# A change to a kernel

A Trainium2 kernel in raw Bass. Each change is traced through the code before it is run; then its result is given, and at the end why.

## The inputs

From the reference program:

~~~python
D_MODEL = 1024
BATCH = 1
SEQ = 128
DEPTH = 2
DEC_BATCH = 1
DEC_SEQ = 1024
PAST_LEN = 128
GRID_W = 64
N_EVEN = (DEPTH + 1) // 2
N_ODD = DEPTH // 2
A_WIDTH = D_MODEL // 2
A_HEADS = 4
A_HEAD_DIM = A_WIDTH // A_HEADS
F_MIN = 1e-30
B_WIDTH = D_MODEL - A_WIDTH
HYENA_ORDER = 2
FILTER_EMB = 33
FILTER_HID = 64
SHORT_CONV = 3
DECAY_TARGET = 1e-2
FAST_DECAY = 0.3
SLOW_DECAY = 1.5
C_HEADS = 4
C_HEAD_DIM = D_MODEL // C_HEADS
ROPE_BASE = 10000.0
N_EXPERTS = 16
EXPERT_FF = 1408
CAP_FACTOR = 2
CHUNK = 64
LN_EPS = 1e-5
DN_ALPHA = (2 * DEPTH) ** 0.25
DN_BETA = (8 * DEPTH) ** -0.25
EVEN_IN = 5 * A_WIDTH + 3 * B_WIDTH
ODD_IN = 4 * D_MODEL
F32 = jnp.float32
kernel_name = 'hgrn2_hyena_retention_ecmoe_diffusion_step'
~~~

The reference program's inputs, by name, type and shape:

~~~text
x_prompt: float32 [1, 128, 1024]
x_sample: float32 [1, 1024, 1024]
state_hgrn: float32 [1, 1, 2, 4, 128, 128]
state_ret: float32 [1, 1, 2, 4, 256, 256]
c: float32 [1, 1024]
c_ctx: float32 [1024]
ada_w: float32 [2, 1024, 6144]
ada_b: float32 [2, 6144]
ln_g: float32 [2, 2, 1024]
ln_b: float32 [2, 2, 1024]
even_w_in: float32 [1, 1024, 4096]
even_w_out: float32 [1, 1024, 1024]
hgrn_lb: float32 [1, 2, 512]
hgrn_norm_w: float32 [1, 512]
hyena_conv_w: float32 [1, 3, 1536]
hyena_conv_b: float32 [1, 1536]
hyena_w1: float32 [1, 33, 64]
hyena_b1: float32 [1, 64]
hyena_w2: float32 [1, 64, 64]
hyena_b2: float32 [1, 64]
hyena_w3: float32 [1, 64, 2048]
hyena_freq: float32 [1, 2, 64]
hyena_bias: float32 [1, 2, 512]
odd_w_in: float32 [1, 1024, 4096]
odd_w_out: float32 [1, 1024, 1024]
ret_decay: float32 [1, 2, 4]
moe_router: float32 [2, 1024, 16]
moe_w1: float32 [2, 16, 1024, 1408]
moe_w3: float32 [2, 16, 1024, 1408]
moe_w2: float32 [2, 16, 1408, 1024]
~~~

## The kernel

This version passes the check below. Parts that the changes do not touch are left out, as marked.

~~~python
import math
from contextlib import ExitStack
import numpy as np
import concourse.bass as bass
from concourse import mybir
F32 = mybir.dt.float32
U32 = mybir.dt.uint32
BF16 = mybir.dt.bfloat16
ALU = mybir.AluOpType
ACT = mybir.ActivationFunctionType
AX = mybir.AxisListType
P = 128
D = 1024
KD = D // P
L_LAT, L_CTX = 1024, 128
# ... lines 16 to 117 left out
def build(nc, I, O):
    ctx = ExitStack()
    with ctx:
# ... lines 121 to 129 left out
        def next_block():
            taken.clear()
            return sem("stage_done"), sem("dve_seq"), sem("act_seq")
        WORDS = 53100
        arena = ctx.enter_context(nc.sbuf_tensor("arena", [P, WORDS], F32))
# ... lines 135 to 141 left out
        def at(off, *dims, parts=P):
            n = int(np.prod(dims))
# ... lines 144 to 162 left out
        stage_done, dve_seq, act_seq = next_block()
        n_stage = {}
        def stage_end(eng, name):
# ... lines 166 to 172 left out
        class Modulation:
# ... lines 174 to 230 left out
            def pe_columns(s, pe):
                pe.wait_ge(s.evac, 6)
                for i, kind in enumerate((0, 1, 3, 4)):
# ... lines 234 to 237 left out
            def columns(s, dve, ch):
# ... lines 239 to 246 left out
                dve.engine_nop().then_inc(s.colt, 1)
        class ModulationBeside(Modulation):
# ... lines 249 to 309 left out
                b, _ = s.buffer(m)
                if m > s.EARLY:
                    sp.wait_ge(s.half, 4 * (m - s.EARLY))
                elif m >= 2:
                    sp.wait_ge(s.used, m - 1 if m < s.EARLY else m)
                sp.dma_start(s.W[b], I["ada_w"][s.l, kh * 512:(kh + 1) * 512, q * D:(q + 1) * D]
                             .rearrange("(k p) n -> p k n", p=P)).then_inc(s.wl[b], 16)
            def rows_half(s, pe, m):
                q, kh = divmod(m, 2)
                b, count = s.buffer(m)
                if m == 0:
                    pe.wait_ge(s.cond, 1)
                pe.wait_ge(s.wl[b], 16 * count)
                for k in range(4):
                    for j in range(4):
                        i = pe.matmul(PS[32 * j:32 * j + 32, 7 if q == 1 else 5, 0:256], s.condp[:, 4 * kh + k, :],
                                      s.W[b][:, k, j * 256:(j + 1) * 256], start=kh == 0 and k == 0, stop=kh == 1 and k == 3)
                i.then_inc(s.used, 1)
            def zero_cond(s, dve):
                dve.memset(s.condp, 0.0).then_inc(s.cz, 1)
            def copy_cond(s, act):
                act.wait_ge(s.cz, 1)
                act.copy(s.condp[:, :, 0:2], condT.rearrange("p c k -> p k c")).then_inc(s.cond, 1)
            def add_bias(s, dve, q):
                if q == 0:
                    dve.wait_ge(s.bl, 16)
                dve.wait_ge(s.used, 2 * q + 2 if q < 2 else s.EARLY + q - 1)
                dve.tensor_tensor(s.row[:, q, :], PS[:, 7 if q == 1 else 5, 0:256], s.row[:, q, :], ALU.add).then_inc(s.evac, 1)
            def turn_columns(s, pe, b):
                pe.wait_ge(s.evac, 6)
                if b:
                    pe.wait_ge(s.colt, b)
                for i, kind in enumerate(((0, 1), (3, 4))[b]):
                    for h in range(2):
                        m = pe.transpose(PS[:, 5, (i * 2 + h) * P:(i * 2 + h) * P + P], s.row[:, kind, h * P:h * P + P], ident)
                m.then_inc(s.colf, 1)
            def take_columns(s, dve, ch, b):
                dve.wait_ge(s.colf, b + 1)
                for i in range(2):
                    ps = PS[:, 5, i * 256:i * 256 + 256].rearrange("p (h j w) -> p j h w", h=2, j=4)
                    m = dve.tensor_copy(modc[s.l][:, 2 * b + i, :, :].rearrange("p (j h) c -> p j h c", h=2), ps[:, :, :, 0:2])
                ch.link(m)
                v = modc[s.l][:, 2 * b + 1, :, :].rearrange("p a b -> p (a b)")
                ch.link(dve.tensor_scalar(v, v, 1.0, None, ALU.add))
                dve.engine_nop().then_inc(s.colt, 1)
        U_TURNS = {(12, 1, 1): (0, 1), (13, 0, 1): (2,), (13, 1, 1): (3,), (14, 0, 1): (4,), (14, 1, 1): (5,),
                   (15, 0, 0): (6,), (15, 0, 1): (7,), (15, 1, 0): (8,)}
        U_EVACS = {12: (0, 1, 2), 13: (3, 4), 14: (5, 6)}
        FOLDED, UP_DOWN, TAPS = 512 + L_CTX, (slice(0, 64), slice(64, P)), (0, 1, 2, 3, 4, 6, 5, 7)
        class Front:
            def __init__(s, mod, u, hgrn):
                s.mod, s.u, s.hgrn = mod, u, hgrn
                hgrn.front = s
                o = [24576]
                def take(n):
                    o[0] += n
                    return o[0] - n
                s.spec = at(16384, 4, 2, 8, P)
                s.dec = at(take(4096), 8, 512)
                taps, tapc = [take(4096)], take(1024)
                s.hst = [at(take(1024), 2, 512) for _ in range(2)]
                taps.append(take(4096))
                s.tap = [at(a, 2, 8, 256) for a in taps]
                s.hdn = at(take(FOLDED), FOLDED)
                s.w3 = at(take(2048), 2, 2, 512)
                x, y, z = take(TOK), take(TOK), take(TOK)
                s.z, s.arg, s.rnd = at(x, TOK, parts=33), at(y, FOLDED), at(z, FOLDED)
                s.prod = [at(x + b * 512, 2, 256) for b in range(2)]
                s.prodc = at(x, 2, 512)
                s.even = [at(y + b * 512, 512) for b in range(2)]
                s.even2 = [at(z + b * 512, 512) for b in range(2)]
                s.w1, s.w2 = at(take(64), 64, parts=33), at(take(64), 64)
                s.v4, s.c4 = at(take(64), 64, parts=4), at(take(4), 4)
                s.drow = at(take(1024), 2, 512, parts=1)
                s.specc, s.decc = at(take(256), 2, P), at(take(512), 512)
                hstc = take(1024)
                s.tapc, s.hstc = at(tapc, 2, 512), at(hstc, 2, 512)
                u.x = [at(9216 + t * D, D) for t in range(7)] + [at(tapc, D), at(hstc, D)]
                assert o[0] + 2048 <= FREE, o
                sm = lambda n: sem(f"fr_{n}")
# ... lines 390 to 395 stand in the diff
            def sync(s, sp):
                m = s.mod
                for dst, src in ((ident, I["ident"]), (s.v4[0:1, :], I["hyena_b1"][0:1, :]),
                                 (s.v4[1:2, :], I["hyena_b2"][0:1, :]), (s.v4[2:4, :], I["hyena_freq"][0]),
                                 (s.z, I["z"]), (s.w1, I["hyena_w1"][0]), (s.w2[0:64, :], I["hyena_w2"][0]),
                                 (s.w2[64:P, :], I["hyena_w2"][0])):
                    sp.dma_start(dst, src).then_inc(s.ld, 16)
                m.load_cond(sp)
                for half in UP_DOWN:
                    sp.dma_start(s.w3[half], I["hyena_w3"][0].rearrange("h (o d c) -> h o d c", o=2, d=2)).then_inc(s.w3l, 16)
                for dst, src in ((s.dec, I["decay_lat"]), (s.drow, I["hyena_bias"][0:1]),
                                 (s.decc, I["decay_ctx"]), (s.specc, I["spec_ctx"])):
                    sp.dma_start(dst, src).then_inc(s.dl, 16)
                for kt in (0, 2, 1, 3):
                    if kt == 1:
                        m.load(sp, 0)
                    sp.dma_start(s.spec[:, kt], I["spec_lat"][kt]).then_inc(s.spl[kt], 16)
                m.load_bias(sp)
                m.load(sp, 1)
                m.load(sp, 2)
                n = 0
                for r in range(4):
                    for kt in range(4):
                        if r == 0 and kt in (1, 3):
                            sp.wait_ge(s.se, n + 1)
                            o = kt // 2
                        n += 2 if r == 0 and kt == 0 else (2 if r == 0 else 1)
                        sp.wait_ge(s.se, n)
                        i = 4 * r + kt
                        if kt % 2 and i < 15:
                            s.store(sp, r, kt)
                        if r == 0 and kt in (1, 3):
                            for half in range(2):
                                sp.dma_start(specD[2 * (kt // 2) + half, 8],
                                             s.hstc[:, :, half * 256:half * 256 + 256]).then_inc(s.stc, 16)
                        if i in (1, 3, 5):
                            m.load(sp, 3 + i // 2)
                        if i == 9:
                            sp.wait_ge(m.full, 6)
                            sp.wait_ge(s.stc, 64)
                            s.u.load(sp)
                        if i == 10:
                            m.store(sp)
                        if i == 11:
                            sp.wait_ge(s.te, 32)
                            for j in range(5):
                                s.hgrn.weights(sp, 0, j)
            def store(s, sp, r, kt):
                for t in range(2):
                    sp.dma_start(specD[r, kt // 2 + 2 * t::4][0:2].rearrange("b p c n -> p b (c n)"),
                                 s.hst[t]).then_inc(s.st[t], 16)
            def store_last(s, sp):
                sp.wait_ge(s.se, s.step(3, 3) + 1)
                s.store(sp, 3, 3)
            def wait_stored(s, sp):
                for b in range(2):
                    sp.wait_ge(s.st[b], 16 * 8)
                sp.wait_ge(s.stc, 64)
                sp.wait_ge(s.mod.st, 64)
            def pe_taps(s, pe, r, i):
                n, o, cs = 8 * r + i, r // 2, slice(r % 2 * 256, r % 2 * 256 + 256)
                if n >= 2:
                    pe.wait_ge(s.te, n - 1)
                j, half = TAPS[i], UP_DOWN[i % 2]
                start, step = (j // 2 * 2, 4) if j < 4 else (j % 2 * 256 + 1, 2)
                pe.matmul(PS[:, n % 2, :], s.hdn[half, start:start + 127 * step + 1:step], s.w3[half, o, :, cs],
                          start=True, stop=True).then_inc(s.tf, 1)
            def pe(s, pe):
                m = s.mod
                pe.wait_ge(s.ld, 128)
                for half in UP_DOWN:
                    mm = pe.matmul(PS[half, 6, 0:4], s.v4, ident[0:4, 0:4], start=True, stop=True)
                mm.then_inc(s.full, 1)
                for layer in range(2):
                    if layer:
                        pe.wait_ge(s.hok, 2)
                    for n, w in enumerate((512, 128)):
                        for half in UP_DOWN:
                            if layer:
                                lhs, rhs = s.w2[half, :], s.hdn[half, n * 512:n * 512 + w]
                            else:
                                t0 = L_LAT if n else half.start * 8
                                lhs, rhs = s.w1, s.z[:, t0:t0 + w]
                            mm = pe.matmul(PS[half, 3 * layer + n, 0:w], lhs, rhs, start=True, stop=True)
                    mm.then_inc(s.full, 1)
                    if layer == 0:
                        m.pe_cond(pe)
                pe.wait_ge(s.hok, 3)
                pe.wait_ge(s.w3l, 32)
                for j in range(8):
                    s.pe_taps(pe, 0, j)
                m.rows(pe, 0)
                n = 0
                for r in range(4):
                    tap = s.tap[r % 2]
                    for kt in range(4):
                        if r == 0:
                            o = kt // 2
                            b = 2 + n % 2 * 2
                            if n >= 2:
                                pe.wait_ge(s.se, n - 1)
                            if kt % 2 == 0:
                                for d in range(2):
                                    mm = pe.matmul(PS[:, b + d, :], s.hdn[UP_DOWN[d], 512:FOLDED], s.w3[UP_DOWN[d], o, d, :],
                                                   start=True, stop=True)
                            else:
                                pe.wait_ge(s.se, n - 1)
                                pe.wait_ge(s.dl, 64)
                                for d in range(2):
                                    mm = pe.matmul(PS[:, b + d, :], s.specc[:, d, :], s.tapc[:, d, :], start=True, stop=True)
                            mm.then_inc(s.sf, 1)
                            n += 1
                        if r + 1 < 4:
                            for j in (2 * kt, 2 * kt + 1):
# ... lines 510 to 515 stand in the diff
                            if odd:
                                pe.wait_ge(s.spl[pair + 2], 16)
                        b = 2 + n % 2 * 2
                        if n >= 2:
                            pe.wait_ge(s.se, n - 1)
                        for q in range(2):
                            tile, j0, w = (pair + 2 * q, 4, 4) if odd else (pair, 2 * q, 2)
                            for d in range(2):
                                for j in range(w):
                                    mm = pe.matmul(PS[:, b + q, d * 256:d * 256 + 256], s.spec[:, tile, d, j0 + j, :],
                                                   tap[:, d, j0 + j, :], start=j == 0, stop=j == w - 1)
                                if q == 0 and d == 1 and odd:
                                    mm.then_inc(s.hf, 1)
                                if q == 1 and d == 1:
                                    mm.then_inc(s.sf, 1)
                                for turn in U_TURNS.get((4 * r + kt, q, d), ()):
                                    s.u.turn(pe, turn)
                        n += 1
                        if 4 * r + kt in (1, 3, 5, 7, 9):
                            m.rows(pe, 1 + (4 * r + kt) // 2)
                        if 4 * r + kt == 10:
                            m.pe_columns(pe)
            def act(s, act, ch):
                m = s.mod
                act.wait_ge(s.full, 1)
                act.copy(s.c4, PS[:, 6, 0:4]).then_inc(s.hok, 1)
                m.act_cond(act)
                for layer in range(2):
                    act.wait_ge(s.a1, layer + 1)
                    act.activation(s.hdn, s.arg, ACT.Sin).then_inc(s.hok, 1)
                act.wait_ge(s.hok, 3)
                for q in range(8):
                    n = s.step(q // 2, q % 2 * 2)
                    act.wait_ge(s.sf, n + 1)
                    if q >= 2:
                        act.wait_ge(s.se, s.step((q - 2) // 2, q % 2 * 2 + 1) + 1)
                    act.copy(s.even[q % 2], PS[:, 2 + n % 2 * 2, :]).then_inc(s.ev, 1)
                    if q == 6:
                        for turn in range(0, 5):
                            s.u.evac(act, turn, 0)
                for turn in range(5, 9):
                    s.u.evac(act, turn, 0)
            def step(s, r, kt):
                return 4 * r + 4 + kt if r else 2 * kt + 1
            def dve_taps(s, dve, ch, r, i):
                j = TAPS[i]
# ... lines 562 to 575 stand in the diff
                for layer in range(2):
                    dve.wait_ge(s.hok, layer + 1)
                    dve.wait_ge(s.full, layer + 2)
                    for n, w in enumerate((512, 128)):
                        mm = dve.tensor_scalar(s.arg[:, n * 512:n * 512 + w], PS[:, 3 * layer + n, 0:w],
                                               s.c4[:, layer:layer + 1], s.c4[:, 2 + layer:3 + layer], ALU.add, ALU.mult)
                    ch.link(mm)
                    ch.link(dve.tensor_scalar(s.rnd, s.arg, 1.0 / (2 * math.pi), None, ALU.mult))
                    ch.link(dve.tensor_scalar(s.rnd, s.rnd, BIG, None, ALU.add))
                    ch.link(dve.tensor_scalar(s.rnd, s.rnd, -BIG, None, ALU.add))
                    hi = 6.28125
                    ch.link(dve.scalar_tensor_tensor(s.arg, s.rnd, -hi, s.arg, ALU.mult, ALU.add))
                    ch.link(dve.scalar_tensor_tensor(s.arg, s.rnd, -(2 * math.pi - hi), s.arg, ALU.mult, ALU.add))
                    dve.tensor_scalar(s.arg, s.arg, 3.1415925, -3.1415925, ALU.min, ALU.max).then_inc(s.a1, 1)
                    if layer == 0:
                        dve.wait_ge(s.a1, 1)
                dve.wait_ge(s.dl, 64)
                dve.wait_ge(s.hok, 3)
                for j in range(8):
                    s.dve_taps(dve, ch, 0, j)
                m.add_bias(dve, 0)
                n = 0
                for r in range(4):
                    for kt in range(4):
                        if r == 0:
                            o = kt // 2
                            dve.wait_ge(s.sf, n + 1)
                            ps = PS[:, 2 + n % 2 * 2:4 + n % 2 * 2, :]
                            if kt % 2 == 0:
                                p = s.prodc
                                dec = s.decc.rearrange("p (d c) -> p d c", d=1).to_broadcast((P, 2, 512))
                                ch.link(dve.tensor_tensor(p, ps, dec, ALU.mult))
                                dve.memset(p[0:1, 1, :], 0.0)
                                ch.link(dve.tensor_tensor(p[0:1, 0, :], p[0:1, 0, :], s.drow[:, o, :], ALU.add))
                                dve.tensor_tensor(s.tapc[:, 0, :], p[:, 0, :], p[:, 1, :], ALU.add)
                                ch.link(dve.tensor_tensor(s.tapc[:, 1, :], p[:, 0, :], p[:, 1, :], ALU.subtract))
                            else:
                                if o:
                                    dve.wait_ge(s.stc, 32)
                                ch.link(dve.tensor_copy(s.hstc, ps))
                            dve.engine_nop().then_inc(s.se, 1)
                            n += 1
                        if r + 1 < 4:
                            for j in (2 * kt, 2 * kt + 1):
                                s.dve_taps(dve, ch, r + 1, j)
                        i, q = 4 * r + kt, 2 * r + kt // 2
                        even = (s.even[q % 2], s.even2[q % 2])
                        if kt % 2 == 0:
                            dve.wait_ge(s.sf, n + 1)
                            dve.wait_ge(s.ev, q + 1)
                            second = PS[:, 3 + n % 2 * 2, :]
                            ch.link(dve.tensor_tensor(even[1], even[0], second, ALU.subtract))
                            ch.link(dve.tensor_tensor(even[0], even[0], second, ALU.add))
                        else:
                            for t in range(2):
                                if t == 0:
                                    dve.wait_ge(s.hf, q + 1)
                                else:
                                    dve.wait_ge(s.sf, n + 1)
                                if q:
                                    dve.wait_ge(s.st[t], 16 * q)
                                odd = PS[:, 2 + t + n % 2 * 2, :]
                                dve.tensor_tensor(s.hst[t][:, 0, :], even[t], odd, ALU.add)
                                m_ = dve.tensor_tensor(s.hst[t][:, 1, :], even[t], odd, ALU.subtract)
                                if i == 15 and t == 0:
                                    for turn in range(7, 9):
                                        s.u.evac(dve, turn, 1)
                            ch.link(m_)
                        dve.engine_nop().then_inc(s.se, 1)
                        n += 1
                        if i in (1, 3, 5, 7, 9):
                            m.add_bias(dve, 1 + i // 2)
                        if i == 10:
                            m.columns(dve, ch)
                        for turn in U_EVACS.get(i, ()):
                            s.u.evac(dve, turn, 1)
        def modulate_tile(eng, out, psum, l, kind, k, lat, act):
            g = 0 if lat else 1
            sc, sh = modc[l][:, kind + 1, k, g:g + 1], modc[l][:, kind, k, g:g + 1]
            if act:
                return eng.activation(out, psum, ACT.Identity, bias=sh, scale=sc)
            return eng.tensor_scalar(out, psum, sc, sh, ALU.mult, ALU.add)
        class MixerInput:
            def __init__(s, uT, mod):
                s.uT, s.mod = uT, mod
                s.ld, s.full = sem("u_in"), sem("u_full")
                s.done = [sem("u_evac_act"), sem("u_evac_dve")]
            def load(s, sp):
                for t in (NL, *range(NL)):
                    sp.dma_start(s.x[t], rows_of(t, 0)).then_inc(s.ld, 16)
            def turn(s, pe, n):
                if n == 0:
                    pe.wait_ge(s.ld, 16 * NT)
                elif n == 1:
                    pe.wait_ge(s.mod.colt, 1)
                else:
                    for d in s.done:
                        pe.wait_ge(d, n - 1)
                for i in range(KD):
                    t, k = (i, n - 1) if n else (NL, i)
                    m = pe.transpose(PS[:, n % 2 * 6 + i // 4, i % 4 * P:i % 4 * P + P],
                                     s.x[t][:, k * P:(k + 1) * P], ident)
                m.then_inc(s.full, 1)
            def evac(s, eng, n, half):
                bank = n % 2 * 6 + half
                eng.wait_ge(s.full, n + 1)
                if n == 0:
                    if half == 0:
                        eng.wait_ge(s.mod.colt, 1)
                    for k in range(half * 4, half * 4 + 4):
                        m = modulate_tile(eng, s.uT[:, k, L_LAT:TOK], PS[:, bank, k % 4 * P:k % 4 * P + P], 0, 0, k,
                                          False, half == 0)
                else:
                    m = modulate_tile(eng, s.uT[:, n - 1, half * 512:half * 512 + 512], PS[:, bank, :], 0, 0, n - 1,
# ... lines 690 to 706 left out
        class Hgrn:
# ... lines 708 to 968 left out
            def dve(s, dve, ch):
                s.begin(dve, ch, 0)
                dve.wait_ge(s.cld, 32)
                for h in range(A_H):
# ... lines 973 to 978 left out
                    for l in range(7):
# ... lines 980 to 990 left out
                        if l == 0:
                            dve.engine_nop().then_inc(s.tfree, 1)
# ... lines 993 to 1023 left out
        class HyenaIn:
# ... lines 1025 to 1302 left out
            def pool(s, pool):
                for n in range(4):
                    s.weight_sums(pool, n)
        class HyenaSplit:
# ... lines 1307 to 1350 left out
            def sync(s, sp):
# ... lines 1352 to 1354 left out
                for r in range(1, 4):
                    for n, t in enumerate(s.PAIRS):
# ... lines 1357 to 1369 left out
            def pe_forward(s, pe, r, lo, hi):
                cs = slice(r % 2 * 256, r % 2 * 256 + 256)
                for f in range(lo, hi):
# ... lines 1373 to 1379 left out
                    for q in range(2):
# ... lines 1381 to 1385 left out
                        for a, ts in enumerate(steps):
# ... lines 1387 to 1400 left out
            def pe_inverse(s, pe, r, lo, hi):
                for j in range(lo, hi):
# ... lines 1403 to 1407 left out
                    for q in range(1 if j == 4 else 2):
                        out = PS[:, 6 + n % 2, q * 256:q * 256 + 256]
                        if j < 2:
                            for i, t in enumerate(s.PAIRS):
# ... lines 1412 to 1429 left out
            def pe_out(s, pe, half, ct):
# ... lines 1431 to 1440 left out
                for q in range(2):
                    for i, t in enumerate(s.PAIRS):
# ... lines 1443 to 1554 left out
            def dve_ctx(s, dve, ch, r, last):
# ... lines 1556 to 1566 left out
                dve.engine_nop().then_inc(s.cx, 1)
                dve.tensor_tensor(G[:, 0, :], A[:, 0, :], B[:, 0, :], ALU.subtract)
                ch.link(dve.tensor_tensor(G[:, 1, :], A[:, 1, :], B[:, 1, :], ALU.add))
                dve.engine_nop().then_inc(s.cx, 1)
            def dve_inverse(s, dve, ch, r, j, last=None):
# ... lines 1572 to 1592 left out
                dve.engine_nop().then_inc(s.ye, 1)
            def dve_out(s, dve, ch, n):
# ... lines 1595 to 1606 left out
                dve.engine_nop().then_inc(s.oe, 1)
# ... lines 1608 to 1634 left out
            def pool(s, pool):
                for r in range(4):
                    GA, GC, GB = s.GA[r % 2], s.GC[r % 2], s.GB[r % 2]
                    if r >= 2:
                        pool.wait_ge(s.yf, 5 * (r - 1))
                    for i, t in enumerate(s.PAIRS):
                        n = 4 * r + i
                        R, B = s.R[n % 2], s.pb[n % 2]
                        pool.wait_ge(s.bv, n + 1)
                        if n >= 2:
                            pool.wait_ge(s.gev, n - 1)
                        pool.tensor_tensor(R[:, :, 1, :], B[:, :, 0, :], B[:, :, 1, :], ALU.subtract).then_inc(s.pq, 1)
                        pool.wait_ge(s.qv, n + 1)
                        pool.wait_ge(s.pq, n + 1)
                        pool.tensor_tensor(GA[:, t], R[:, 0], R[:, 1], ALU.subtract).then_inc(s.ga, 1)
                        if i % 2 == 0 and n:
                            pool.wait_ge(s.g4, n)
                        pool.tensor_tensor(s.ge[i % 2], R[:, 0], R[:, 1], ALU.add).then_inc(s.gev, 1)
                        if i % 2:
                            pool.wait_ge(s.gev, n + 1)
                            pool.tensor_tensor(GC[:, i // 2], s.ge[0], s.ge[1], ALU.add).then_inc(s.g4, 1)
                            pool.tensor_tensor(GB[:, i // 2], s.ge[0], s.ge[1], ALU.subtract).then_inc(s.g4, 1)
# ... lines 1657 to 1660 left out
        class Tail:
# ... lines 1662 to 1711 left out
            def sync(s, sp):
# ... lines 1713 to 1720 left out
                for i, n in enumerate(("ln_g", "ln_b")):
# ... lines 1722 to 1750 left out
            def pool(s, pool):
                pool.wait_ge(s.lns, 1)
                for i in range(NL):
                    s.residual(pool, i)
                s.merge(pool)
# ... lines 1756 to 1765 left out
            def merge(s, pool):
# ... lines 1767 to 1804 left out
                for i, h in enumerate((64, 32, 16, 8, 4, 2, 1)):
# ... lines 1806 to 1963 left out
            def dve_half(s, dve, ch, i, n):
# ... lines 1965 to 1968 left out
                dve.engine_nop().then_inc(s.ge, 1)
# ... lines 1970 to 1994 left out
            def dve_aff(s, dve, ch, i):
# ... lines 1996 to 1998 left out
                dve.engine_nop().then_inc(s.ae, 1)
            def dve_low(s, dve, ch):
                dve.wait_ge(s.af, 1)
                ch.link(dve.tensor_copy(s.low, PS[0:LOW, 7, 0:256]))
                dve.engine_nop().then_inc(s.ae, 1)
# ... lines 2004 to 2012 left out
            def dve(s, dve, ch):
# ... lines 2014 to 2028 left out
                dve.engine_nop().then_inc(s.cok, 1)
                first, last = s.low, s.affT[:, HALF:L_LAT]
                done = 0
                for i in range(NT):
                    if i:
                        ch.link(s.dve_half(dve, ch, i, 0))
                    if i and i < NT:
                        dve.wait_ge(s.tf, i)
                        dve.engine_nop().then_inc(s.ud, 1)
# ... lines 2038 to 2044 left out
                    if i == NT - 1:
                        ch.link(dve.tensor_copy(s.pos[0], s.ind[0]))
                        dve.engine_nop().then_inc(s.lo, 1)
# ... lines 2048 to 2061 left out
                dve.engine_nop().then_inc(s.ud, 1)
# ... lines 2063 to 2069 left out
                for b, v in enumerate((s.posc, s.valc)):
# ... lines 2071 to 2077 left out
                dve.engine_nop().then_inc(s.hk, 1)
# ... lines 2079 to 2081 left out
                dve.engine_nop().then_inc(s.hk, 1)
# ... lines 2083 to 2090 left out
                dve.engine_nop().then_inc(s.ch, 1)
# ... lines 2092 to 2094 left out
        class Experts:
# ... lines 2096 to 2153 left out
            def pool(s, pool):
                s.gather(pool, 0)
                for e in range(E_N):
                    if e + 1 < E_N:
                        if e:
                            pool.wait_ge(s.xt, e)
                        s.gather(pool, e + 1)
                    pool.wait_ge(s.te, 2 * e + 2)
                    if e:
                        pool.wait_ge(s.sc, 16 * e)
                    pool.indirect_dma_start(yD, bass.IndirectOffsetOnAxis(s.idx[:, e:e + 1], 0), s.out, None,
                                            compute_op=ALU.add).then_inc(s.sc, 16)
# ... lines 2166 to 2341 left out
        class MoeEnd:
# ... lines 2343 to 2424 left out
            def pool(s, pool):
                for i in range(NT - 1):
                    o = s.o[i]
                    if i in s.ON_POOL:
                        pool.wait_ge(s.na, i + 1)
                        pool.tensor_tensor(o, o, s.ln[:, 0, :], ALU.mult).then_inc(s.pg, 1)
                        pool.wait_ge(s.pg, s.ON_POOL.index(i) + 1)
                    else:
                        pool.wait_ge(s.mg, s.gains(i + 1))
                    pool.tensor_tensor(o, o, s.ln[:, 1, :], ALU.add).then_inc(s.done, 1)
# ... lines 2435 to 2437 left out
        class LayerInput:
# ... lines 2439 to 2462 left out
            def sync_rows(s, sp):
                for i, n in enumerate(("ln_g", "ln_b")):
# ... lines 2465 to 2475 left out
            def pool(s, pool):
                pool.wait_ge(s.ll, 32)
                for i in range(NT):
                    pool.wait_ge(s.na, i + 1)
                    if i >= 2:
                        pool.wait_ge(s.hs[i % 2], 16 * (i // 2))
                    pool.tensor_tensor(s.out[i % 2], s.x[i % 6], s.ln[:, 0, :], ALU.mult).then_inc(s.hm, 1)
                    pool.wait_ge(s.hm, i + 1)
                    pool.tensor_tensor(s.out[i % 2], s.out[i % 2], s.ln[:, 1, :], ALU.add).then_inc(s.ho, 1)
# ... lines 2485 to 2521 left out
            def fold(s, dve, ch):
# ... lines 2523 to 2527 left out
                dve.engine_nop().then_inc(s.cok, 1)
        class Retention:
# ... lines 2530 to 2612 left out
            def sync(s, sp):
# ... lines 2614 to 2629 left out
                for h in range(C_H):
# ... lines 2631 to 2634 left out
                    for i, d in enumerate((1, 0)):
# ... lines 2636 to 2668 left out
            def pool(s, pool):
                s.feed.pool(pool)
                s.key_sums(pool, 0)
                s.query_decays(pool, 0)
                for h in range(1, C_H):
                    pool.wait_ge(s.of, NT * h - 1)
                    s.key_sums(pool, h)
                    s.gate_sums(pool, h)
# ... lines 2677 to 2774 left out
            def pe_keys(s, pe, h):
# ... lines 2776 to 2780 left out
                for j, W in enumerate((W1, W2)):
# ... lines 2782 to 2819 left out
            def late_gates(s, pe):
                for i, t in enumerate(LATE):
# ... lines 2822 to 2999 left out
            def act_late(s, act):
                for i, t in enumerate(LATE):
# ... lines 3002 to 3037 left out
            def dve_decay(s, dve, ch, h, part):
# ... lines 3039 to 3046 left out
                elif part == 1:
                    dve.wait_ge(s.dok, 2 * h + 1)
                    ch.link(dve.tensor_tensor(dm, dm, s.dist[:, 1, :], ALU.mult))
                    dve.engine_nop().then_inc(s.dreq, 1)
                else:
# ... lines 3052 to 3054 left out
                    dve.engine_nop().then_inc(s.mok, 1)
# ... lines 3056 to 3107 left out
            def rotate(s, dve, ch, h, i, q, k):
# ... lines 3109 to 3127 left out
                dve.engine_nop().then_inc(s.pe_, 1)
# ... lines 3129 to 3168 left out
            def dve(s, dve, ch):
# ... lines 3170 to 3172 left out
                for h in range(C_H):
# ... lines 3174 to 3187 left out
                            if c < NL - 1:
                                dve.wait_ge(s.ub, u - 2)
                            dve.scalar_tensor_tensor(s.Sb[:, c - 1, a, :], s.Sb[:, c, a, :], gc[1],
                                                     PS[:, s.UPD[(u - 1) % 4], 0:256], ALU.mult, ALU.add).then_inc(s.ub, 1)
                    for a in range(2):
                        u += 1
                        dve.wait_ge(s.uf, u)
                        dve.tensor_copy(s.Sf[1][:, a, :], PS[:, s.UPD[(u - 1) % 4], 0:256]).then_inc(s.ub, 1)
                    for c in range(NT):
                        n = h * NT + c
                        if c < NL:
                            if c == 0:
                                dve.wait_ge(s.st, 64 * h + 32)
                            else:
                                dve.wait_ge(s.of, n)
                            for a in range(2):
                                u += 1
                                dve.wait_ge(s.uf, u)
                                U = PS[:, s.UPD[(u - 1) % 4], 0:256]
                                if c < NL - 1:
                                    if c:
                                        dve.wait_ge(s.ub, u - 2)
                                    dve.scalar_tensor_tensor(s.Sf[(c + 1) % 2][:, a, :], s.Sf[c % 2][:, a, :], gc[0],
                                                             U, ALU.mult, ALU.add).then_inc(s.ub, 1)
                                else:
                                    dve.tensor_copy(s.Sf[0][:, a, :], U).then_inc(s.ub, 1)
                        o = PS[:, s.OUT[n % 2], 0:256]
                        dve.wait_ge(s.of, n + 1)
                        st = s.stt[:, 0:6]
                        ch.link(dve.bn_stats(st, o))
                        ch.link(dve.bn_aggr(s.stt[:, 6:8], st))
                        dve.tensor_scalar(s.stt[:, 8:9], s.stt[:, 7:8], EPS, None, ALU.add).then_inc(s.var, 1)
                        dve.wait_ge(s.sd, n + 1)
                        ch.link(dve.reciprocal(s.stt[:, 10:11], s.stt[:, 9:10]))
                        if n >= 2:
                            dve.wait_ge(s.yf, n - 1)
                        ch.link(dve.tensor_scalar(s.rp[n % 2], o, s.stt[:, 6:7], s.stt[:, 10:11],
                                                  ALU.subtract, ALU.mult))
                        dve.engine_nop().then_inc(s.oe, 1)
                        dve.tensor_tensor(s.rp[n % 2], s.rp[n % 2], s.g[:, c, :], ALU.mult).then_inc(s.yo, 1)
        uT0 = at(0, KD, TOK)
        yT0 = at(33792, KD, TOK)
        hv, hx1 = at(24576, NT, 512), at(29184, NT, 512)
        h0, h1 = at(0, NT, D), at(18432, NT, D)
        uT1, yT1 = at(0, KD, TOK), at(9216, KD, TOK)
        def picks(o):
            n = E_N + 1
            return at(o, NT, E_N), (at(o + 144, n).bitcast(U32), at(o + 144 + n, n), at(o + 144 + 2 * n, 2, P))
        aff0, pick0 = picks(9216)
        aff1, pick1 = picks(27648)
        wts0, wts1 = (29184, 16384), (0, 4096)
        conv0 = HyenaSplit(hv, hx1, yT0, wts0)
        mod0 = Modulation(0, [at(b * 8192, KD, D) for b in range(2)], FREE - 2048)
        hyena0 = HyenaIn(uT0, 9216, hv, hx1, yT0, conv0)
        hgrn0 = Hgrn(uT0, yT0, 9216, 43008, 33792 + 4 * TOK, hyena0)
        blocks = [[
            Front(mod0, MixerInput(uT0, mod0), hgrn0), hgrn0, hyena0, conv0,
        ]]
        next_block()
        end_ln = at(2048, 2, D)
        end_in = [(end_ln[:, i, :], I[n][1, 1:2, :].to_broadcast((P, D))) for i, n in enumerate(("ln_g", "ln_b"))]
        first_cols = at(RET_COLS, 2, KD)
        ring = [at(RET_COLS + 16 + b * KD * 256, KD, 256) for b in range(3)]
        first_in = [(first_cols, I["ln_cols"][0, 1])] + [(ring[b], odd_piece(0, j)) for b, j in enumerate((2, 3, 0))]
        experts0 = Experts(0, pick0, 9728, 33792, 36096, 38144, 10240, ModulationBeside(1, 39168, 24576, 0), first_in)
        tail0 = Tail(0, yT0, h0, wts0, 24576, 43008, aff0, pick0, experts0, 26624, (22016, 23040))
        conv0.tail = tail0
        blocks.append([tail0, experts0])
        next_block()
        mixer1 = Retention(uT1, yT1, 18432, wts1, ring, LayerInput(1, uT1, 23040, experts0.yc, first_cols, indirect[0][2]))
        experts1 = Experts(1, pick1, 28160, 0, 11520, 13568, 36352, None, end_in)
        tail1 = Tail(1, yT1, h1, wts1, 40320, 42368, aff1, pick1, experts1, 34304, (8192, 51800))
        mixer1.tail = tail1
        blocks.append([
            mixer1, tail1, experts1,
            MoeEnd(1, 20480, 2048, experts1.yc, indirect[1][2]),
        ])
        nums = sorted(v.num for v in pool)
        assert nums == list(range(nums[0], nums[-1] + 1))
        for i, stages in enumerate(blocks):
# ... lines 3268 to 3274 stand in the diff
        def _(sp):
            for s in stages:
                s.sync(sp)
                stage_end(sp, "sp")
        @block.gpsimd
        def _(pool):
            for s in stages:
                if isinstance(s, with_pool):
                    s.pool(pool)
                stage_end(pool, "pool")
        @block.tensor
        def _(pe):
            for s in stages:
                s.pe(pe)
                stage_end(pe, "pe")
        @block.scalar
        def _(act):
            ch = Chain(act, act_seq)
            for s in stages:
                s.act(act, ch)
                stage_end(act, "act")
        @block.vector
        def _(dve):
            ch = Chain(dve, dve_seq)
            for s in stages:
                s.dve(dve, ch)
                stage_end(dve, "dve")
OUTS = {"y_prompt": (1, L_CTX, D), "y_sample": (1, L_LAT, D),
        "new_state_hgrn": (1, 1, 2, A_H, P, P), "new_state_ret": (1, 1, 2, C_H, C_HD, C_HD)}
def hgrn_panels(w):
    w = w[0, :, :5 * AW].reshape(KD, P, 5, A_H, P)[:, :, (0, 2, 3, 1, 4)]
    return np.ascontiguousarray(w.transpose(3, 1, 2, 0, 4).reshape(A_H, P, 5, KD, P))
def expert_panels(w1, w3, w2):
    out = np.empty((DEPTH, E_N, KF, P, 3, KD, P), np.float32)
    for q, w in enumerate((w1, w3)):
        out[:, :, :, :, q] = np.asarray(w).reshape(DEPTH, E_N, KD, P, KF, P).transpose(0, 1, 4, 3, 2, 5)
    out[:, :, :, :, 2] = np.asarray(w2).reshape(DEPTH, E_N, KF, P, KD, P)
    return out.reshape(DEPTH, E_N, KF, P, 3 * D)
def bias_strips(b):
    out = np.zeros((DEPTH, 4, 32, 6, 256), np.float32)
    out[:, :, 0:2] = b.reshape(DEPTH, 6, 4, 256).transpose(0, 2, 1, 3)[:, :, None]
    return out.reshape(DEPTH, P, 6, 256)
def kernel(**inputs):
    from concourse import bacc
    from concourse.bass_utils import run_bass_kernel_spmd
    nc = bacc.Bacc("TRN2", target_bir_lowering=False, num_devices=1)
    arrays = {n: np.ascontiguousarray(a) for n, a in inputs.items() if n != "hgrn_lb" and n[:5] != "moe_w"}
    arrays["expert_panels"] = expert_panels(inputs["moe_w1"], inputs["moe_w3"], inputs["moe_w2"])
    norms = np.stack([arrays["ln_g"], arrays["ln_b"]], 2)
    arrays["ln_cols"] = np.ascontiguousarray(norms.reshape(DEPTH, 2, 2, KD, P).transpose(0, 1, 4, 2, 3))
    arrays.update({n: np.ascontiguousarray(a) for n, a in CONST.items()})
    arrays["hgrn_w"] = hgrn_panels(arrays["even_w_in"])
    arrays["ada_bias"] = bias_strips(arrays.pop("ada_b"))
    I = {n: nc.dram_tensor(n, a.shape, F32, kind="ExternalInput").ap() for n, a in arrays.items()}
    O = {n: nc.dram_tensor(n + "_out", shape, F32, kind="ExternalOutput").ap() for n, shape in OUTS.items()}
    build(nc, I, O)
    r = run_bass_kernel_spmd(nc, [arrays], core_ids=[0])
    return tuple(r.results[0][n + "_out"] for n in OUTS)
~~~

## The check

Each version is built for the chip and then run in the instruction-level simulator with its race detector on. The run must end, and the outputs must be finite and agree with the reference within bounds. A version can fail by a data race, a semaphore race, a deadlock, NaN or inf, wrong values, a read of memory that it has not written, or a refusal by the build. The simulator fills memory that was never written with NaN and refuses most reads of bytes that still belong to an earlier tile.

## Change 1, to the kernel above

~~~diff
--- before.py
+++ after.py
@@ -390,6 +390,7 @@
                 s.ld, s.w3l, s.dl, s.spl = sm("in"), sm("w3_in"), sm("decay_in"), [sm(f"spec_in{n}") for n in range(4)]
                 s.full, s.a1, s.hok = sm("mlp_full"), sm("arg"), sm("mlp_ok")
                 s.tf, s.te = sm("tap_full"), sm("tap_evac")
+                s.pr, s.tp = sm("tap_product"), sm("tap_sum")
                 s.sf, s.se, s.ev = sm("spec_full"), sm("spec_evac"), sm("spec_even")
                 s.hf = sm("spec_first_half")
                 s.st, s.stc = [sm(f"stored{b}") for b in range(2)], sm("ctx_stored")
@@ -510,6 +511,8 @@
                                 s.pe_taps(pe, r + 1, j)
                         if kt == 0:
                             pe.wait_ge(s.te, 8 * (r + 1))
+                            if r == 0:
+                                pe.wait_ge(s.tp, 8)
                         pair, odd = divmod(kt, 2)
                         if r == 0:
                             pe.wait_ge(s.spl[pair], 16)
@@ -562,14 +565,25 @@
                 n, o, cs = 8 * r + i, r // 2, slice(r % 2 * 256, r % 2 * 256 + 256)
                 p, tap = s.prod[n % 2], s.tap[r % 2]
                 dve.wait_ge(s.tf, n + 1)
+                if 2 <= n < 10:
+                    dve.wait_ge(s.tp, n - 1)
                 dec = s.dec[:, j:j + 1, cs].to_broadcast((P, 2, 256))
                 ch.link(dve.tensor_tensor(p, PS[:, n % 2, :].rearrange("p (d c) -> p d c", d=2), dec, ALU.mult))
                 if j == 0:
                     dve.memset(p[0:1, 1, :], 0.0)
                     ch.link(dve.tensor_tensor(p[0:1, 0, :], p[0:1, 0, :], s.drow[:, o, cs], ALU.add))
-                dve.tensor_tensor(tap[:, 0, j, :], p[:, 0, :], p[:, 1, :], ALU.add)
+                if r:
+                    dve.tensor_tensor(tap[:, 0, j, :], p[:, 0, :], p[:, 1, :], ALU.add)
+                else:
+                    dve.engine_nop().then_inc(s.pr, 1)
                 ch.link(dve.tensor_tensor(tap[:, 1, j, :], p[:, 0, :], p[:, 1, :], ALU.subtract))
                 dve.engine_nop().then_inc(s.te, 1)
+            def pool(s, pool):
+                tap = s.tap[0]
+                for n, j in enumerate(TAPS):
+                    p = s.prod[n % 2]
+                    pool.wait_ge(s.pr, n + 1)
+                    pool.tensor_tensor(tap[:, 0, j, :], p[:, 0, :], p[:, 1, :], ALU.add).then_inc(s.tp, 1)
             def dve(s, dve, ch):
                 m = s.mod
                 m.dve_cond(dve)
@@ -3268,7 +3282,7 @@
             if i:
                 nc.all_engine_barrier(sems_to_clear=range(nums[0], nums[-1] + 1))
                 n_stage.clear()
-            run_block(nc, stages, stage_end, (Tail, Experts, MoeEnd, Retention, HyenaIn, HyenaSplit), act_seq, dve_seq)
+            run_block(nc, stages, stage_end, (Front, Tail, Experts, MoeEnd, Retention, HyenaIn, HyenaSplit), act_seq, dve_seq)
 def run_block(nc, stages, stage_end, with_pool, act_seq, dve_seq):
     with nc.Block() as block:
         @block.sync
~~~

### Trace

1. The hunks in order.
- Front.__init__ gains two semaphores, `s.pr` (tap_product) and `s.tp` (tap_sum).
- Front.pe at r = 0, kt = 0 gains `pe.wait_ge(s.tp, 8)` after the wait on `s.te`.
- dve_taps gains `if 2 <= n < 10: dve.wait_ge(s.tp, n - 1)`. For r = 0 its sum into `tap[:, 0, j, :]` is replaced by an `engine_nop` that increments `s.pr`. For r ≥ 1 the DVE sum stays.
- A new `Front.pool` runs eight trips, reading `s.prod[n % 2]`, writing `s.tap[0][:, 0, j, :]` and incrementing `s.tp`.
- The with_pool tuple gains Front.

2. Operand legality of the Pool add. `p` comes from `s.prod` and `tap` from `s.tap`, both made with `at(...)` in the SBUF arena, so PSUM is not involved. Shapes are [128, 256] fp32 for both inputs. tap is `at(a, 2, 8, 256)`, so `tap[:, 0, j, :]` is [128, 256] as well. The operands are legal for Pool.

3. Does the `s.pr` increment cover the product? In trip n = 0 (j = 0), DVE writes p by a linked multiply, memsets `p[0:1, 1, :]`, adds drow into `p[0:1, 0, :]` with a link, and then issues `engine_nop().then_inc(s.pr, 1)`. The nop reaches the engine, and the Trainium skill's PSUM page says the ScalarE and VectorE queues are strict FIFO. The Chain body is left out, but the last product write is linked before the nop. The memset is an earlier instruction than that linked add. The nop therefore stands behind every write of p. Pool trip n waits `s.pr >= n + 1`, and only DVE increments pr, to 8 in all.

4. Pool and DVE both read p during the trip: Pool for the sum, DVE for `tap[:, 1, j, :]`. These two reads of SBUF do not conflict. The writes go to half 0 and half 1 of tap, which are disjoint.

5. Reuse of prod within the tap trips, by hand.
- n = 0 and 1 have no tp wait. prod[0] and prod[1] have no earlier Pool reader. `s.z` shares x, but `s.hok` 3 follows the PE reads of z as before.
- n = 2 waits tp ≥ 1, so Pool trip 0 has read prod[0].
- n = 5 waits tp ≥ 4, which means trips 0 to 3 are done, and trip 3 used prod[1].
- n = 7 waits tp ≥ 6, so trip 5 on prod[1] is done.
- n = 8 (r = 1, i = 0) waits tp ≥ 7, and n = 9 waits tp ≥ 8.
These waits close reuse by the tap products themselves. After n = 7, DVE knows only that Pool trips 0 to 5 are finished. Trips 6 and 7 are still unacknowledged, and they read prod[0] and prod[1].

6. What does DVE write between n = 7 and n = 8? Front.dve runs eight dve_taps for r = 0 and then `m.add_bias(dve, 0)`. At r = 0, kt = 0 it then waits `dve.wait_ge(s.sf, n + 1)` with n = 0. It takes `p = s.prodc` and issues `dve.tensor_tensor(p, ps, dec, ALU.mult)`. Only after that block come the r = 1 taps with their tp waits.

Addresses: `s.prod = [at(x + b * 512, 2, 256) ...]` gives words x..x+511 and x+512..x+1023. `s.prodc = at(x, 2, 512)` is 1024 words, x..x+1023. prodc is exactly prod[0] and prod[1] together. The question is whether its first write is ordered after Pool trips 6 and 7.

7. Each route to that order is tested.
- Direct: the most recent tp wait on DVE is the one at n = 7, tp ≥ 6. That covers neither trip 6 nor trip 7.
- Through `s.sf`: PE increments sf for the first time after the context matmuls into banks 2 and 3. Before it PE has waited on ld, hok, w3l, te through pe_taps, and whatever `m.pe_cond(pe)` and `m.rows(pe, 0)` need. PE's `wait_ge(s.tp, 8)` stands later in program order, after `mm.then_inc(s.sf, 1)` and after the pe_taps for r = 1. So sf ≥ 1 carries nothing from tp.
- Through add_bias: mod0 is the base Modulation, whose rows and add_bias are left out. Pool's program in this block starts with Front.pool, which increments only `s.tp`. Every wait on `s.tp` in the printed lines is in pe after the first sf or in dve_taps.
- Through ACT: its waits here are full, a1, hok, sf and ev, and none of them comes from Pool.
- Through `s.te`: this is incremented by DVE's own nop and does not depend on Pool.

Nothing orders the prodc multiply after Pool's reads in trips 6 and 7. The old code kept both reads and the overwrite on DVE, with the te nop and a link between them. Moving the sum to Pool removed that order, and the added DVE waits that cover trips 6 and 7, those at n = 8 and 9, stand after the first prodc write. The weight load that add_bias may wait on can make the gap long in time, but elapsed time is not an edge.

8. If Pool lags, its sum for TAPS[6] or TAPS[7] would mix in prodc values and corrupt tap[0]. The unordered read and write is present whatever the timing.

9. Remaining places. The tap[0] readers on PE at r = 0, kt = 0 wait te ≥ 8 and tp ≥ 8, so both halves are written. Later kt steps follow in program order. For r = 2, DVE rewrites tap[0] after n = 9 has waited tp ≥ 8, so Pool's writes are done. The PE readers are released by the same te/sf flow as before.

10. Deadlock: Pool trip n needs pr n + 1, which DVE gives in trip n. DVE trip n needs tp n − 1, which Pool gives in trip n − 2. PE needs 8 and gets 8. The last value, 8, is waited on by both sides, with no cycle. tp and pr have one incrementing engine each, so their counts are unambiguous.

11. Block wiring: Front is now in the tuple, so `s.pool(pool)` runs before HyenaIn.pool. `stage_end(pool, "pool")` was already called for every stage. The semaphore allocator is left out, so whether two more names fit cannot be formed. No arena space is added.

12. Weighing. The handshake is sound for the tap products and tap[0]. It leaves out the alias prodc, which DVE overwrites at r = 0, kt = 0 while Pool trips 6 and 7 may still be reading prod[0] and prod[1]. No semaphore path covers it. The forecast is that the race detector reports DVE's prodc write against Pool's read. Wrong values would be only a consequence on slow-Pool schedules.

Verdict before the run: it fails with a data race (chance of passing: 7 in 100).

### Result

The version failed with a data race.

~~~text
RaceCondition: Single-core race (core 0)
WRITE(arena) without proper synchronization with prior op READ(arena) which is Pool instruction #12, but this WRITE is only synchronized with Pool instructions through #11.
Prior Instruction I-306 :  PL TensorTensor wait:S[fr_tap_product]>=7 out=[dt.float32@arena_set+29952:[[53100, 128], [1, 256]]] in=[dt.float32@arena_set+42624:[[53100, 128], [1, 256]], dt.float32@arena_set+42880:[[53100, 128], [1, 256]]] op=AluOpType.add  update:S[fr_tap_sum]++1
Current Instruction I-3976 : DVE TensorTensor wait:S[fr_spec_full]>=1 out=[dt.float32@arena_set+42624:[[53100, 128], [1, 1024]]] in=[dt.float32@PS_set+1024:[[4096, 128], [1, 1024]], dt.float32@arena_set+47556:[[53100, 128], [0, 2], [1, 512]]] op=AluOpType.mult  update:S[dve_seq]++1
~~~

## Trying a fix

Steps 6 and 7 found it. Pool #12 is trip 6 (`fr_tap_product`>=7) reading `prod[0]` at 42624 and 42880. DVE I-3976 writes `prodc` from 42624, ordered only through Pool #11, trip 5. `tp` must reach 8 before that write, covering trip 7 too.

~~~diff
--- before.py
+++ after.py
@@ -617,4 +617,5 @@
                             ps = PS[:, 2 + n % 2 * 2:4 + n % 2 * 2, :]
                             if kt % 2 == 0:
+                                dve.wait_ge(s.tp, 8)
                                 p = s.prodc
                                 dec = s.decc.rearrange("p (d c) -> p d c", d=1).to_broadcast((P, 2, 512))
~~~

All eight Pool sums now complete before DVE writes `prodc`, so both halves of the alias are covered. Pool needs only `pr` up to 8, which DVE has already given, so no cycle arises. The waits at `kt` 0 and 2 use a final count of 8. Later `te` increments inherit the order. The remaining risk is the left-out code: the semaphore allocator, `Chain`, or a second race in later stages that this one hid. Chance of passing: 93 in 100.

The patched version passed the check.

The pass confirms that waiting for all eight Pool sums before the first `prodc` write cures the fault; the patched version was not run on a chip. It gives up the overlap of DVE's context product with Pool's last sums. The DVE waits at n = 8 and 9 now add no order, though the pass does not test their removal. The named risks in the left-out allocator, `Chain` and later stages did not appear.

## Why change 1 failed

The deciding rule is from the Trainium skill's architecture page: engines run independently, and unsynchronized access to the same memory is a real hazard. In the passing kernel both product readers and the overwriter were DVE instructions, with linked results between them. A chip could therefore sum overwritten products if Pool lags; not run.

The trace in hindsight. The forecast was right. Step 6 decided it, by laying `s.prodc` over both `s.prod` buffers, and step 7 showed that no edge joins them. Step 7 has false details. It says that `s.te` does not depend on Pool and that `sf >= 1` carries nothing from tp. DVE's te nops for n = 2 to 7 follow its tp waits, and PE waits for te up to 6 before the first sf, so sf carries Pool trips 0 to 3; trips 6 and 7 stay uncovered. ACT's waits are given as "full, a1, hok, sf and ev". The printed `act` increments `s.ev` and waits on `s.se`; the conclusion stands, since DVE waits on `s.ev` only after its first `prodc` write, and `s.se` is first raised after that write. The result settles the doubt over the left-out `m.rows` and `m.add_bias`: they gave no ordering with trip 6. Step 3 rested on the left-out Chain, and step 11 on the left-out allocator; the patched version built and passed with both. The trace named no second fault, and the patched version showed none.

To carry over. When a read of a scratch buffer moves to another engine, check every later writer of those addresses, including tiles under other names such as `s.prodc`, and check that the last trips' reads are waited for before the first of those writes.
